# A change to a kernel

A Trainium2 kernel in Tile for eight cores. Each change is traced through the code before it is run; then its result is given, and at the end why.

## The inputs

From the reference program:

~~~python
D_MODEL = 1024
BATCH = 1
SEQ = 128
DEPTH = 1
DEC_BATCH = 1
DEC_SEQ = 512
PAST_LEN = 128
GRID_W = 64
N_HEADS = 6
HEAD_DIM = 64
V_DIM = 2 * HEAD_DIM
ATTN_QK_WIDTH = N_HEADS * 2 * HEAD_DIM
ATTN_V_WIDTH = N_HEADS * V_DIM
N_FOURIER_GROUPS = 4
FOURIER_GROUP_DIM = 64
FOURIER_WIDTH = N_FOURIER_GROUPS * FOURIER_GROUP_DIM
IN_WIDTH = 2 * ATTN_QK_WIDTH + ATTN_V_WIDTH + FOURIER_WIDTH + 2 * D_MODEL
N_EXPERTS = 16
CAPACITY_FACTOR = 2
D_FF = 2816
ROPE_THETA = 10000.0
Q_BLOCK = 128
EPS = 1e-6
SUBLN_EPS = 1e-5
N_MOD = 6
kernel_name = 'hybrid_diffusion_diffattn_fnet_ec'
_drawn_inputs = setup_float32
def setup_float32(seed: int = 0) -> dict:
    key = jax.random.key(0)
    ks = jax.random.split(key, 32)
    f32 = jnp.float32
    nrm = lambda k, shape, s: jax.random.normal(k, shape, f32) * s
    return {
        'x_prompt': nrm(ks[0], (BATCH, SEQ, D_MODEL), 1.0),
        'x_sample': nrm(ks[1], (DEC_BATCH, DEC_SEQ, D_MODEL), 1.0),
        'c': nrm(ks[2], (DEC_BATCH, D_MODEL), 1.0),
        'cache_k': nrm(ks[3], (DEC_BATCH, DEPTH, N_HEADS, PAST_LEN, 2 * HEAD_DIM), 1.0),
        'cache_v': nrm(ks[4], (DEC_BATCH, DEPTH, N_HEADS, PAST_LEN, V_DIM), 1.0),
        'c_ctx': nrm(ks[5], (D_MODEL,), 1.0),
        'w_mod': nrm(ks[6], (DEPTH, D_MODEL, N_MOD * D_MODEL), 0.5 * D_MODEL ** -0.5),
        'b_mod': nrm(ks[7], (DEPTH, N_MOD * D_MODEL), 0.02),
        'g_pre_mix': 1.0 + nrm(ks[8], (DEPTH, D_MODEL), 0.02),
        'g_post_mix': 1.0 + nrm(ks[9], (DEPTH, D_MODEL), 0.02),
        'g_pre_ffn': 1.0 + nrm(ks[10], (DEPTH, D_MODEL), 0.02),
        'g_post_ffn': 1.0 + nrm(ks[11], (DEPTH, D_MODEL), 0.02),
        'w_in': nrm(ks[12], (DEPTH, D_MODEL, IN_WIDTH), D_MODEL ** -0.5),
        'lam_q1': nrm(ks[13], (DEPTH, HEAD_DIM), 0.1),
        'lam_k1': nrm(ks[14], (DEPTH, HEAD_DIM), 0.1),
        'lam_q2': nrm(ks[15], (DEPTH, HEAD_DIM), 0.1),
        'lam_k2': nrm(ks[16], (DEPTH, HEAD_DIM), 0.1),
        'g_subln': 1.0 + nrm(ks[17], (DEPTH, V_DIM), 0.02),
        'w_proj_attn': nrm(ks[18], (DEPTH, ATTN_V_WIDTH, D_MODEL), ATTN_V_WIDTH ** -0.5),
        'w_proj_fourier': nrm(ks[19], (DEPTH, FOURIER_WIDTH, D_MODEL), FOURIER_WIDTH ** -0.5),
        'w_out': nrm(ks[20], (DEPTH, D_MODEL, D_MODEL), D_MODEL ** -0.5),
        'w_router': nrm(ks[21], (DEPTH, D_MODEL, N_EXPERTS), D_MODEL ** -0.5),
        'w_gate': nrm(ks[22], (DEPTH, N_EXPERTS, D_MODEL, D_FF), D_MODEL ** -0.5),
        'w_up': nrm(ks[23], (DEPTH, N_EXPERTS, D_MODEL, D_FF), D_MODEL ** -0.5),
        'w_down': nrm(ks[24], (DEPTH, N_EXPERTS, D_FF, D_MODEL), D_FF ** -0.5),
    }
def setup_float32(seed=0):
    import zlib
    import numpy as np
    out = dict(_drawn_inputs(seed))
    spreads = {}
    factors = {'g_post_ffn': 8.0, 'lam_k1': 2.902, 'lam_k2': 2.874, 'g_subln': 3.295}
    for name, (base, spread) in spreads.items():
        noise = np.random.default_rng([zlib.crc32(name.encode()), seed]).standard_normal(out[name].shape)
        drawn = base * np.exp(spread * noise) if base else spread * noise
        out[name] = __import__('jax').numpy.asarray(drawn.astype(out[name].dtype))
    for name, factor in factors.items():
        out[name] = (out[name] * factor).astype(out[name].dtype)
    return out
def setup_inputs():
    return {k: jnp.asarray(v).astype(jnp.bfloat16) for k, v in setup_float32(0).items()}
~~~

## The kernel

This version passes the check below. Parts that the changes do not touch are left out, as marked.

~~~python
import numpy as np
import concourse.bass as bass
from concourse import mybir
C8 = ("core_a", "core_b", "hbm")
F32 = mybir.dt.float32
BF = mybir.dt.bfloat16
ACT = mybir.ActivationFunctionType
ALU = mybir.AluOpType
AX = mybir.AxisListType
GROUPS = [list(range(8))]
NF = 2816
def input_shard_spec():
    e = (None, C8, None, None)
    return {"w_gate": e, "w_up": e, "w_down": e, "w_mod": (None, None, C8), "b_mod": (None, C8)}
def _tables():
    import ml_dtypes
    bf = ml_dtypes.bfloat16
    p = np.arange(128)
    ident = np.eye(128)
    swap = np.zeros((128, 128))
    for dst in range(128):
        i = dst % 32
        if i < 16:
            swap[dst + 16, dst] = -1.0
        else:
            swap[dst - 16, dst] = 1.0
    fr = 10000.0 ** (-(p % 16) / 16.0)
# ... lines 28 to 50 left out
def kernel(tc, ins, outs):
    nc = tc.nc
    V, S, G, T, SY = nc.vector, nc.scalar, nc.gpsimd, nc.tensor, nc.sync
# ... lines 54 to 60 left out
    def mm(out, lhsT, rhs, start, stop):
        return T.matmul(out, lhsT, rhs, start=start, stop=stop, skip_group_check=True)
    def hl(hi, lo, src, eng=None):
        S.copy(hi, src)
        V.tensor_tensor(lo, src, hi, ALU.subtract)
    wg, wu, wd = ins["w_gate"], ins["w_up"], ins["w_down"]
    last_w = []
    def wdma(out, in_):
        i = SY.dma_start(out=out, in_=in_)
        if len(last_w) >= 3:
            tc.add_manual_dep(
                i.ins, last_w[-3].ins.name, mybir.DependencyInfo(mybir.DependencyClass.Sync, mybir.DependencyReason.DATA), reason="pace"
            )
        last_w.append(i)
        return i
    import contextlib
    st = contextlib.ExitStack()
    with st:
        keep = st.enter_context(tc.sbuf_pool(name="keep", bufs=1))
        psum_st = contextlib.ExitStack()
        psum = psum_st.enter_context(tc.psum_pool(name="psum", bufs=1))
        big = st.enter_context(tc.sbuf_pool(name="big", bufs=1))
        KB = 1024
        class Zone:
            def __init__(self, lo, hi):
                self.pos, self.hi = int((lo - 16) * KB), int((hi - 16) * KB)
            def tile(self, shape, dt, name, bufs=1):
                n = int(np.prod(shape[1:])) * (4 if dt == F32 else 2)
                n = (n + 31) // 32 * 32
                off = self.pos
                self.pos += n * bufs
                assert self.pos <= self.hi, (name, self.pos, self.hi)
                if bufs == 1:
                    return big.tile(shape, dt, name=name, offset=off)
                return lambda i: big.tile(shape, dt, name=f"{name}{i}", offset=off + (i % bufs) * n)
        nbank = [0]
        def bank(name, dt=F32, b=None):
            if b is None:
                b = nbank[0] % 8
                nbank[0] += 1
            return psum.tile([128, 512 if dt == F32 else 1024], dt, name=name, tag=f"ps{b}")
        NS = 39
        slots = []
        loaded = [0]
        units = {}
        order = []
        for e in range(2):
            for u in range(11):
                order += [(e, 0, u), (e, 1, u)]
            order += [(e, 2, u) for u in range(11)]
        def free_zone(lo, hi):
            a = lo
            while a + 4 <= hi + 1e-6:
                slots.append(int((a - 16) * KB))
                a += 4
        def load(n):
            for _ in range(n):
                i = loaded[0]
                if i >= len(order):
                    return
                e, wch, u = order[i]
                t = big.tile([128, 2048], BF, name=f"w{i}", offset=slots[i] if i < NS else slots[i - NS])
                if wch == 2:
                    v = t[:].rearrange("p (a d) -> p a d", a=2)
                    wdma(v, wd[0, e, u * 256:(u + 1) * 256, :].rearrange("(p a) d -> p a d", a=2))
                else:
                    v = t[:].rearrange("p (k f) -> p k f", k=8)
                    w = wg if wch == 0 else wu
                    wdma(v, w[0, e, :, u * 256:(u + 1) * 256].rearrange("(k p) f -> p k f", p=128))
                units[e, wch, u] = v
                loaded[0] += 1
        ident = keep.tile([128, 128], F32, name="identf")
        idb = keep.tile([128, 128], BF, name="idb")
        ones = keep.tile([128, 128], F32, name="ones")
        wint = keep.tile([128, 896], BF, name="wint")
        dum = keep.tile([128, 1], F32, name="dum")
        iota = keep.tile([128, 64], F32, name="iota")
        msks = keep.tile([128, 2], F32, name="msks")
        vT = keep.tile([128, 64], F32, name="vT")
        mall = keep.tile([128, 48, 2], F32, name="mall")
        epsb = keep.tile([128, 1], F32, name="epsb")
        wr = keep.tile([128, 8, 16], BF, name="wr")
        lam = keep.tile([128, 4], F32, name="lam")
        nhalf = keep.tile([128, 5], F32, name="nhalf")
        expz = Zone(16, 26)
        a1x, g2x, s2x, xTo = [expz.tile([128, 8, 80], F32, name=n) for n in ("a1x", "g2x", "s2x", "xTo")]
        mix = Zone(26, 44.375)
        hpool = Zone(49, 89)
        xpool = Zone(99, 131)
        att = Zone(99, 131)
        four = Zone(131, 155)
        rop = Zone(155, 171)
        wpo = Zone(171, 203)
        gpay = mix.tile([128, 8, 2, 80], F32, name="gpay")
        grec = mix.tile([128, 8, 2, 80], F32, name="grec")
        opay = mix.tile([128, 8, 2, 80], BF, name="opay")
        orec = mix.tile([128, 8, 2, 80], BF, name="orec")
        kvz = Zone(44.375, 49)
        kvp = kvz.tile([128, 2, 128], BF, name="kvp")
        kvr = kvz.tile([128, 8, 2, 128], BF, name="kvr")
        man_st = contextlib.ExitStack()
        man_st.enter_context(tc.manual_schedule(engines={mybir.EngineType.PE, mybir.EngineType.DVE, mybir.EngineType.Activation, mybir.EngineType.SP}))
        vrc = keep.tile([22, 128], BF, name="vrc")
        SY.dma_start(out=vrc[0:8, :], in_=ins["c"][0].rearrange("(k p) -> k p", p=128))
        SY.dma_start(out=vrc[16:22, :], in_=ins["b_mod"][0].rearrange("(k p) -> k p", p=128))
        S.dma_start(out=vrc[8:16, :], in_=ins["c_ctx"].rearrange("(k p) -> k p", p=128))
        wm = xpool.tile([128, 8, 768], BF, name="wm")
        wmsrc = ins["w_mod"][0].rearrange("(k p) f -> p k f", p=128)
        SY.dma_start(out=wm[:, 0:4], in_=wmsrc[:, 0:4])
        S.dma_start(out=wm[:, 4:8], in_=wmsrc[:, 4:8])
        xt = xpool.tile([128, 5, 1024], BF, name="xt")
        xsrc = ins["x_sample"][0].rearrange("(i p) d -> p i d", p=128)
        SY.dma_start(out=xt[:, 0:2], in_=xsrc[:, 0:2])
        SY.dma_start(out=xt[:, 2:4], in_=xsrc[:, 2:4])
        SY.dma_start(out=xt[:, 4], in_=ins["x_prompt"][0])
        G.memset(idb[:], 0.0)
        G.affine_select(idb[:], idb[:], [[-1, 128]], ALU.not_equal, 1.0, base=0, channel_multiplier=1)
        vrow = keep.tile([48, 128], BF, name="vrow")
        G.memset(vrow[:], 0.0)
        for j, nm in enumerate(["g_pre_mix", "g_post_mix", "g_pre_ffn", "g_post_ffn"]):
            G.dma_start(out=vrow[8 * j:8 * j + 8, :], in_=ins[nm][0].rearrange("(k p) -> k p", p=128))
        G.dma_start(out=vrow[38:39, :], in_=ins["g_subln"][0:1, :])
        G.memset(ones[:], 1.0)
        G.memset(nhalf[:], -0.5)
        G.tensor_copy(ident[:], idb[:])
        win = hpool.tile([128, 5, 8, 128], BF, name="win")
        winsrc = ins["w_in"][0].rearrange("(k p) f -> p k f", p=128)
        def win_load(j, base):
            return SY.dma_start(out=win[:, j], in_=winsrc[:, :, bass.ds(pid * 128 + base, 128)])
        win_load(0, 0)
        pv = bank("pv", BF, 1)
        T.transpose(pv[:, 0:22], vrc[:], idb[0:22, 0:22])
        cnd = keep.tile([128, 22], F32, name="cnd")
        V.tensor_copy(cnd[:], pv[:, 0:22])
        ce = keep.tile([128, 16], F32, name="ce")
        S.activation(ce[:], cnd[:, 0:16], ACT.Tanh, scale=0.5)
        V.scalar_tensor_tensor(ce[:], ce[:], 1.0, cnd[:, 0:16], ALU.add, ALU.mult)
        mv = keep.tile([128, 8, 4], BF, name="mv")
        cev = ce[:].rearrange("p (s k) -> p k s", s=2)
        V.tensor_copy(mv[:, :, 0:2], cev)
        V.tensor_tensor(mv[:, :, 2:4], cev, mv[:, :, 0:2], ALU.subtract)
        pm = bank("pm", F32, 0)
        for k in range(8):
            for c in range(6):
                mm(pm[:, c * 4:c * 4 + 4], wm[:, k, c * 128:(c + 1) * 128], mv[:, k, :], k == 0 and c == 0, k == 7)
        ms = keep.tile([128, 6, 4], F32, name="ms")
        mloc = keep.tile([128, 6, 2], F32, name="mloc")
        V.tensor_copy(ms[:], pm[:, 0:24].rearrange("p (c s) -> p c s", s=4))
        V.tensor_tensor(mloc[:], ms[:, :, 0:2], ms[:, :, 2:4], ALU.add)
        mready = V.scalar_tensor_tensor(mloc[:], mloc[:], 0.5, cnd[:, 16:22].unsqueeze(2).broadcast_to([128, 6, 2]), ALU.mult, ALU.add)
        with tc.collective(replica_groups=GROUPS, shared_outs=[mall[:]], sems=1) as cc:
            cc.remote_dma_broadcast_einops(
# ... lines 213 to 215 left out
        def after(i, dep):
            tc.add_manual_dep(
                i.ins, dep.ins.name, mybir.DependencyInfo(mybir.DependencyClass.Sync, mybir.DependencyReason.DATA), reason="pace"
            )
        after(win_load(1, 768), mready)
        win_load(2, 1536)
        ck = mix.tile([128, 128], BF, name="ck")
        SY.dma_start(out=ck[:], in_=ins["cache_k"][0, 0, bass.ds(head, 1)].rearrange("o t d -> (o t) d"))
        ca = rop.tile([128, consta.shape[1]], F32, name="ca")
# ... lines 225 to 230 left out
        vhi = att.tile([128, 6, 128], BF, name="vhi")
        vlo = att.tile([128, 6, 128], BF, name="vlo")
        cb = four.tile([128, 2, 1792], BF, name="cb")
        SY.dma_start(out=cb[:], in_=d_cb[:, :].rearrange("p (a f) -> p a f", a=2))
        lamr = mix.tile([128, 4, 64], BF, name="lamr")
        for j, nm in enumerate(["lam_q1", "lam_k1", "lam_q2", "lam_k2"]):
            G.dma_start(out=lamr[:, j, :], in_=ins[nm][0:1, :].broadcast_to([128, 64]))
        wpa = wpo.tile([128, 6, 1024], BF, name="wpa")
        wpf = wpo.tile([128, 2, 1024], BF, name="wpf")
        wo = wpo.tile([128, 8, 1024], BF, name="wo")
# ... lines 241 to 243 left out
        xo = mix.tile([80, 1024], BF, name="xo")
# ... lines 245 to 250 left out
        def mod(i):
            return mall[:, 8 * i:8 * i + 8, :]
        def gv(j):
            return vT[:, 8 * j:8 * j + 8]
        ss = keep.tile([128, 5], F32, name="ss")
        junk = xpool.tile([128, 1024], BF, name="junk")
        xT = hpool.tile([128, 8, 640], BF, name="xT")
# ... lines 258 to 266 left out
        rst = keep.tile([128, 5], F32, name="rst")
        rd5 = xpool.tile([128, 5, 128], F32, name="rd5")
        rstb = four.tile([128, 640], F32, name="rstb")
# ... lines 270 to 272 left out
        gs1 = keep.tile([128, 8, 2], F32, name="gs1")
        V.tensor_scalar(gs1[:], mod(1), 1.0, None, ALU.add)
        V.tensor_tensor(gs1[:], gs1[:], gv(0).unsqueeze(2).broadcast_to([128, 8, 2]), ALU.mult)
        shm = keep.tile([128, 8, 2, 2], BF, name="shm")
        V.tensor_copy(shm[:, :, :, 0], mod(0))
        V.tensor_tensor(shm[:, :, :, 1], mod(0), shm[:, :, :, 0], ALU.subtract)
        hhi = hpool.tile([128, 8, 640], BF, name="hhi")
        hlo = hpool.tile([128, 8, 640], BF, name="hlo")
        bq, bk, bv, bp = [bank(n, F32, i) for i, n in enumerate(("bq", "bk", "bv", "bp"))]
        bsh = bank("bsh", F32, 4)
        zb = keep.tile([128, 5, 2], F32, name="zb")
        qhi = att.tile([128, 640], BF, name="qhi")
        qlo = att.tile([128, 640], BF, name="qlo")
        khi = att.tile([128, 768], BF, name="khi")
        klo = att.tile([128, 768], BF, name="klo")
        vf = four.tile([128, 5, 128], F32, name="vf")
        zff = rop.tile([128, 640], F32, name="zf", bufs=2)
        t2f = rop.tile([128, 512], F32, name="t2", bufs=2)
        zts = [zff(0), zff(1)]
        def prep(k):
            for s, sl in ((0, slice(0, 512)), (1, slice(512, 640))):
                g_ = gs1[:, k, s:s + 1]
                S.activation(hhi[:, k, sl], xT[:, k, sl], ACT.Copy, scale=g_)
                V.scalar_tensor_tensor(hlo[:, k, sl], xT[:, k, sl], g_, hhi[:, k, sl], ALU.mult, ALU.subtract)
        def qkmm(k):
            for hx in (hhi, hlo):
                f = k == 0 and hx is hhi
                l = k == 7 and hx is hlo
                mm(bq[:], win[:, 0, k], hx[:, k, 0:512], f, l)
                mm(bp[:, 0:128], win[:, 0, k], hx[:, k, 512:640], f, l)
                if hx is hhi:
                    mm(bsh[:, 0:4], win[:, 0, k], shm[:, k].rearrange("p s h -> p (s h)"), f, k == 7)
                mm(bk[:], win[:, 1, k], hx[:, k, 0:512], f, l)
                mm(bp[:, 128:256], win[:, 1, k], hx[:, k, 512:640], False, l)
                if hx is hhi:
                    mm(bsh[:, 4:8], win[:, 1, k], shm[:, k].rearrange("p s h -> p (s h)"), False, k == 7)
        def vmm(k):
            for hx in (hhi, hlo):
                f = k == 0 and hx is hhi
                l = k == 7 and hx is hlo
                mm(bv[:], win[:, 2, k], hx[:, k, 0:512], f, l)
                mm(bp[:, 256:384], win[:, 2, k], hx[:, k, 512:640], False, l)
                if hx is hhi:
                    mm(bsh[:, 8:12], win[:, 2, k], shm[:, k].rearrange("p s h -> p (s h)"), False, k == 7)
# ... lines 317 to 330 left out
        lt = mix.tile([128, 2, 64], F32, name="lt")
# ... lines 332 to 340 left out
        vz = xz.tile([128, 640], F32, name="vz")
        gef_ = xz.tile([128, 640], F32, name="ge")
        gb = {}
        def gate_mm(j, b0, b1, k0, k1):
            gb[j] = b0, b1
            for k in range(k0, k1):
                for hx in (hhi, hlo):
                    f = k == 0 and hx is hhi
                    l = k == 7 and hx is hlo
                    mm(b0, win[:, 3 + j, k], hx[:, k, 0:512], f, l)
                    mm(b1[:, 0:128], win[:, 3 + j, k], hx[:, k, 512:640], f, l)
                    if hx is hhi:
                        mm(b1[:, 128:132], win[:, 3 + j, k], shm[:, k].rearrange("p s h -> p (s h)"), False, k == 7)
        def gate_fin(j):
            ge = gef_
            b0, b1 = gb[j]
            V.reduce_sum(zb[:, 3 + j], b1[:, 128:132].rearrange("p (s h) -> p s h", s=2), axis=AX.X)
            V.tensor_scalar(zb[:, 3 + j], zb[:, 3 + j], 0.5, None, ALU.mult)
            V.tensor_tensor(ge[:, 0:512], b0, rstb[:, 0:512], ALU.mult)
            V.tensor_tensor(ge[:, 512:640], b1[:, 0:128], rstb[:, 512:640], ALU.mult)
            S.activation(gpay[:, :, j, 0:64], ge[:, 0:512].rearrange("p (s t) -> p s t", s=8), ACT.Tanh, scale=0.5, bias=zb[:, 3 + j, 0:1])
            S.activation(gpay[:, :, j, 64:80], ge[:, 512:640].rearrange("p (s t) -> p s t", s=8), ACT.Tanh, scale=0.5, bias=zb[:, 3 + j, 1:2])
        V.reduce_sum(zb[:, 0:3], bsh[:, 0:12].rearrange("p (j s h) -> p j s h", j=3, s=2), axis=AX.X)
        for j, src in enumerate((bq, bk)):
# ... lines 365 to 394 left out
        pfn = att.tile([128, 2, 640], F32, name="p", bufs=2)
        mxf = att.tile([128, 12], F32, name="mx", bufs=5)
        ahf = att.tile([128, 640], BF, name="ah", bufs=2)
        alf = att.tile([128, 640], BF, name="al", bufs=2)
        sqf = att.tile([128, 128], F32, name="sq", bufs=2)
        on = att.tile([128, 5, 128], F32, name="on")
# ... lines 401 to 405 left out
        def nkeys(qi):
            return 128 if qi == 4 else 640
        def s_mm(qi):
            qs = slice(qi * 128, qi * 128 + 128)
            sbk[qi] = bs = [apsum.tile([128, 1024], F32, name="bs", tag=f"s{c}") for c in range(2)]
# ... lines 411 to 421 left out
        def s_max(qi):
            mx, bs, nk = mxs[qi], sbk[qi], nkeys(qi)
            for c in range(2):
                V.reduce_max(mx[:, c:c + 1], bs[c][:, 384:384 + nk], axis=AX.X)
                V.tensor_scalar(mx[:, 4 + c:5 + c], mx[:, c:c + 1], -0.125, None, ALU.mult)
        def s_exp(qi, c):
            mx, bs, nk = mxs[qi], sbk[qi], nkeys(qi)
            if c == 0:
                pts[qi] = pfn(pos_[qi])
            p = pts[qi]
            if True:
                S.activation(p[:, c, 0:nk], bs[c][:, 384:384 + nk], ACT.Exp, scale=0.125, bias=mx[:, 4 + c:5 + c], accum_out=mx[:, 8 + c:9 + c])
        def s_mix(qi):
            mx, p, nk = mxs[qi], pts[qi], nkeys(qi)
            V.reciprocal(mx[:, 10:12], mx[:, 8:10])
            V.scalar_tensor_tensor(mx[:, 9:10], mx[:, 11:12], lam[:, 2:3], mx[:, 8:9], ALU.mult, ALU.mult)
            V.scalar_tensor_tensor(p[:, 0, 0:nk], p[:, 1, 0:nk], mx[:, 9:10], p[:, 0, 0:nk], ALU.mult, ALU.add)
        def a_tr(qi):
            p, nt = pts[qi], nkeys(qi) // 128
            pt = ptb[qi] = apsum.tile([128, 1024], F32, name="pt", tag="pt")
            for t in range(nt):
                T.transpose(pt[:, t * 128:(t + 1) * 128], p[:, 0, t * 128:(t + 1) * 128], ident[:])
            ahs[qi] = ahf(pos_[qi]), alf(pos_[qi])
        def a_hi(qi):
            nk = nkeys(qi)
            S.copy(ahs[qi][0][:, 0:nk], ptb[qi][:, 0:nk])
        def a_lo(qi):
            ah, al = ahs[qi]
            nk = nkeys(qi)
            V.tensor_tensor(al[:, 0:nk], ptb[qi][:, 0:nk], ah[:, 0:nk], ALU.subtract)
        pos = {}
        def a_av(qi):
            ah, al = ahs[qi]
            po = pos[qi] = apsum.tile([128, 512], F32, name="po", tag="po")
# ... lines 456 to 470 left out
        def a_fin(qi):
            mx = mxs[qi]
            V.tensor_scalar(on[:, qi], pos[qi][:, 0:128], mx[:, 10:11], mx[:, 1:2], ALU.mult, ALU.mult)
        bt = xz.tile([128, 8, 128], F32, name="bt")
        bh = four.tile([128, 5, 128], BF, name="bh")
        bl = four.tile([128, 5, 128], BF, name="bl")
        def dmm(out, terms):
            seq = []
            for idx, toff, r in terms:
                rh = cb[:, 0, 0:1536].rearrange("p (a t) -> p a t", a=3)[:, toff:toff + 2, r * 128:(r + 1) * 128]
                rl = cb[:, 1, 0:1536].rearrange("p (a t) -> p a t", a=3)[:, toff:toff + 2, r * 128:(r + 1) * 128]
                h_, l_ = (vhi[:, 5], vlo[:, 5]) if idx == 5 else (bh[:, idx], bl[:, idx])
                seq += [(h_, rh), (l_, rh), (h_, rl)]
            for n, (l, rr_) in enumerate(seq):
                mm(out, l, rr_, n == 0, n == len(seq) - 1)
        xh = four.tile([128, 2, 640], BF, name="xh")
        xl = four.tile([128, 2, 640], BF, name="xl")
        fmm = att.tile([128, 640], F32, name="fmm")
        def fft_a():
            G.tensor_tensor(bt[:, 6:8], vf[:, 0:2], vf[:, 2:4], ALU.add)
            G.tensor_tensor(bt[:, 2:4], vf[:, 0:2], vf[:, 2:4], ALU.subtract)
            G.tensor_tensor(bt[:, 0], bt[:, 6], bt[:, 7], ALU.add)
            G.tensor_tensor(bt[:, 1], bt[:, 6], bt[:, 7], ALU.subtract)
            G.tensor_tensor(bt[:, 4], vf[:, 3], vf[:, 1], ALU.subtract)
            G.tensor_copy(vhi[:, 1:6], vf[:])
            G.tensor_copy(bh[:], bt[:, 0:5])
            G.tensor_tensor(vlo[:, 1:6], vf[:], vhi[:, 1:6], ALU.subtract)
            G.tensor_tensor(bl[:], bt[:, 0:5], bh[:], ALU.subtract)
        def fft_b(r):
            terms = [[(0, 0, 0)], [(2, 0, 1), (4, 1, 1)], [(1, 0, 2)], [(2, 0, 3), (3, 1, 3)], [(5, 0, 0)]][r]
            o = apsum.tile([128, 512], F32, name="pf", tag="pf")[:, 0:256].rearrange("p (a u) -> p a u", a=2)
            dmm(o, terms)
            if r < 4:
                dsth = xh[:, :, 0:512].rearrange("p a (u r) -> p a r u", r=4)[:, :, r]
                dstl = xl[:, :, 0:512].rearrange("p a (u r) -> p a r u", r=4)[:, :, r]
            else:
                dsth, dstl = xh[:, :, 512:640], xl[:, :, 512:640]
            w = 2.0 if r == 4 else 1.0
            S.activation(dsth, o, ACT.Copy, scale=w)
            return lambda: V.scalar_tensor_tensor(dstl, o, w, dsth, ALU.mult, ALU.subtract)
        def fft_c(t0, n):
            o = apsum.tile([128, 512], F32, name="pf", tag="pf")[:, 0:n]
            sl = slice(t0, t0 + n)
            seq = []
            for a in range(2):
                cs = slice(1536 + a * 128, 1536 + a * 128 + 128)
                seq += [(cb[:, 0, cs], xh[:, a, sl]), (cb[:, 1, cs], xh[:, a, sl]), (cb[:, 0, cs], xl[:, a, sl])]
            for m, (l, r) in enumerate(seq):
                mm(o, l, r, m == 0, m == 5)
            S.activation(fmm[:, sl], o, ACT.Copy, scale=msks[:, 1:2])
# ... lines 521 to 527 left out
        gt = apsum.tile([128, 1024], F32, name="gt", tag="pt")
# ... lines 529 to 534 left out
        free_zone(49, 89)
        load(14)
        pieces = [lambda r=r: fft_b(r) for r in range(5)] + [lambda a=a: fft_c(*a) for a in ((0, 256), (256, 256), (512, 128))]
        def piece():
            if pieces:
                f = pieces.pop(0)()
                if f is not None:
                    late.append(f)
        late = []
        def flush():
            while late:
                late.pop(0)()
        for n, i in enumerate(seq_):
            nx = seq_[n + 1] if n < 4 else None
            if nx is not None:
                s_max(nx)
# ... lines 551 to 571 left out
        gsub = keep.tile([128, 1], F32, name="gsub")
        V.tensor_scalar(gsub[:], vT[:, 38:39], 1.0 - (0.8 - 0.6 * float(np.exp(0.0))), msks[:, 0:1], ALU.mult, ALU.mult)
        pay = four.tile([128, 640], F32, name="pay")
        for i0, n in ((0, 4), (4, 1)):
            pt = apsum.tile([128, 1024], F32, name="pot", tag="pt") if n == 4 else apsum.tile([128, 512], F32, name="pot", tag="pf")
            for i in range(n):
                T.transpose(pt[:, i * 128:(i + 1) * 128], on[:, i0 + i], ident[:])
            sl = slice(i0 * 128, (i0 + n) * 128)
            V.scalar_tensor_tensor(pay[:, sl], pt[:, 0:n * 128], gsub[:], fmm[:, sl], ALU.mult, ALU.add)
        for sl, d0, w in ((slice(0, 512), 0, 64), (slice(512, 640), 64, 16)):
            hi = opay[:, :, 0, d0:d0 + w]
            lo = opay[:, :, 1, d0:d0 + w]
            hl(hi, lo, pay[:, sl].rearrange("p (s t) -> p s t", s=8))
        S.activation(dum[:], opay[:, 7, 0, 64:65], ACT.Sqrt, scale=0.0)
        att_st.close()
        psum = st.enter_context(tc.psum_pool(name="psum2", bufs=1))
        pk = psum.tile([128, 1024], BF, name="pk", tag="ps1")
        T.transpose(pk[:, 0:128], khi[:, 640:768], idb[:])
        S.copy(kvp[:, 0], pk[:, 0:128])
        G.tensor_copy(kvp[:, 1], vhi[:, 5])
        with tc.collective(replica_groups=GROUPS, shared_outs=[grec[:], orec[:]], sems=2) as cc:
# ... lines 593 to 600 left out
        G.memset(epsb[:], 1e-6)
        G.iota(iota[:], [[1, 64]], base=0, channel_multiplier=0, allow_small_or_imprecise_dtypes=True)
        man_st.close()
        pxo = bank("pxo", BF)
        for k in range(8):
            T.transpose(pxo[:, k * 80:(k + 1) * 80], xo[:, k * 128:(k + 1) * 128], idb[0:80, 0:80])
        V.tensor_copy(xTo[:], pxo[:, 0:640].rearrange("p (k t) -> p k t", k=8))
        tb = keep.tile([128, 8, 2, 3], F32, name="tb")
        V.tensor_tensor(tb[:, :, :, 0], mod(2), gv(1).unsqueeze(2).broadcast_to([128, 8, 2]), ALU.mult)
        V.tensor_tensor(tb[:, :, :, 1], mod(5), gv(3).unsqueeze(2).broadcast_to([128, 8, 2]), ALU.mult)
        V.tensor_scalar(tb[:, :, :, 2], mod(4), 1.0, None, ALU.add)
        V.tensor_tensor(tb[:, :, :, 2], tb[:, :, :, 2], gv(2).unsqueeze(2).broadcast_to([128, 8, 2]), ALU.mult)
        for s, sl in ((0, slice(0, 64)), (1, slice(64, 80))):
            w = sl.stop - sl.start
            for dst, src in ((a1x, tb[:, :, s, 0]), (g2x, tb[:, :, s, 2]), (s2x, mod(3)[:, :, s])):
                G.tensor_copy(dst[:, :, sl], src.unsqueeze(2).broadcast_to([128, 8, w]))
        a2e = Zone(99, 119).tile([128, 8, 80], BF, name="a2e")
        for s, sl in ((0, slice(0, 64)), (1, slice(64, 80))):
            G.tensor_copy(a2e[:, :, sl], tb[:, :, s, 1].unsqueeze(2).broadcast_to([128, 8, sl.stop - sl.start]))
        a2r = keep.tile([80, 1024], BF, name="a2r")
        pa2 = bank("pa2", BF)
        for k in range(8):
            T.transpose(pa2[0:80, k * 128:(k + 1) * 128], a2e[:, k], idb[:])
        V.tensor_copy(a2r[:], pa2[0:80, :])
        selb = keep.tile([128, 16], F32, name="selb")
        sel = keep.tile([128, 5, 80], BF, name="sel")
        V.reduce_sum(selb[:], ident[:].rearrange("p (r j) -> p j r", r=8), axis=AX.X)
        G.memset(sel[:], 0.0)
        for g in range(5):
            G.tensor_copy(sel[:, g, g * 16:g * 16 + 16], selb[:])
        free_zone(131, 155)
        free_zone(119, 131)
        load(9)
        tok = Zone(99, 119)
        tok2 = Zone(99, 119)
        mgh = tok.tile([128, 8, 80], BF, name="mgh")
        mgl = tok.tile([128, 8, 80], BF, name="mgl")
        ta = tok.tile([128, 4, 80], F32, name="ta")
        tf = tok.tile([128, 4, 80], F32, name="tf")
        for hf in range(2):
            pa, pf = bank("pa"), bank("pfb")
            for d4 in range(4):
                dt_ = hf * 4 + d4
                ds_ = slice(dt_ * 128, dt_ * 128 + 128)
                o = slice(d4 * 80, d4 * 80 + 80)
                for e in range(6):
                    for a in range(2):
                        mm(pa[:, o], wpa[:, e, ds_], orec[:, e, a], e == 0 and a == 0, e == 5 and a == 1)
                for e in range(2):
                    for a in range(2):
                        mm(pf[:, o], wpf[:, e, ds_], orec[:, 6 + e, a], e == 0 and a == 0, e == 1 and a == 1)
            h4 = slice(hf * 4, hf * 4 + 4)
            V.scalar_tensor_tensor(ta[:], grec[:, h4, 0], 1.0, pa[:, 0:320].rearrange("p (k t) -> p k t", k=4), ALU.add, ALU.mult)
            V.scalar_tensor_tensor(tf[:], grec[:, h4, 1], 1.0, pf[:, 0:320].rearrange("p (k t) -> p k t", k=4), ALU.add, ALU.mult)
            V.tensor_tensor(ta[:], ta[:], tf[:], ALU.add)
            S.activation(mgh[:, h4], ta[:], ACT.Copy, scale=0.5)
            V.scalar_tensor_tensor(mgl[:, h4], ta[:], 0.5, mgh[:, h4], ALU.mult, ALU.subtract)
        ya = tok.tile([128, 8, 80], F32, name="ya")
        ysq = tok.tile([128, 8, 80], F32, name="ysq")
        pys = [bank("py"), bank("py")]
        for k in range(8):
            for e in range(8):
                o = pys[e // 4][:, (e % 4) * 80:(e % 4) * 80 + 80]
                mm(o, wo[:, k, e * 128:(e + 1) * 128], mgh[:, k], k == 0 and e % 4 == 0, False)
                mm(o, wo[:, k, e * 128:(e + 1) * 128], mgl[:, k], False, k == 7)
        def tt2(out, in0, in1, op):
            V.tensor_tensor(out[:, 0:5], in0[:, 0:5], in1[:, 0:5], op)
            G.tensor_tensor(out[:, 5:8], in0[:, 5:8], in1[:, 5:8], op)
        r2_ = []
        def norm_rstd(name):
            b = bank("pn")
            for k in range(8):
                mm(b[:, 0:80], ones[:], ysq[:, k], k == 0, k == 7)
            r = tok.tile([128, 80], F32, name=name)
            S.activation(r[:], b[:, 0:80], ACT.Sqrt, scale=1.0 / 1024, bias=epsb[:])
            V.reciprocal(r[:], r[:])
            r2_.insert(0, r)
            return r[:].unsqueeze(1).broadcast_to([128, 8, 80])
        for hf in range(2):
            h4 = slice(hf * 4, hf * 4 + 4)
            v = pys[hf][:, 0:320].rearrange("p (k t) -> p k t", k=4)
            S.activation(ysq[:, h4], v, ACT.Square)
            V.tensor_tensor(ya[:, h4], v, a1x[:, h4], ALU.mult)
        free_zone(171, 203)
        load(8)
        r1 = norm_rstd("r1")
        x1 = Zone(116.25, 119).tile([128, 8, 80], F32, name="x1")
        tt2(ya, ya, r1, ALU.mult)
        tt2(x1, xTo, ya, ALU.add)
        S.activation(ysq[:, 0:5], x1[:, 0:5], ACT.Square)
        S.activation(ysq[:, 5:8], x1[:, 5:8], ACT.Square)
        tt2(ya, x1, g2x, ALU.mult)
        r2 = norm_rstd("r2")
        S.activation(dum[:], r2_[0][:, 0:1], ACT.Exp)
        h2b = keep.tile([128, 8, 80], BF, name="h2b")
        h2l = tok.tile([128, 8, 80], BF, name="h2l")
        tt2(ya, ya, r2, ALU.mult)
        tt2(ya, ya, s2x, ALU.add)
        for ks in (slice(0, 5), slice(5, 8)):
            S.copy(h2b[:, ks], ya[:, ks])
        tt2(h2l, ya, h2b, ALU.subtract)
        free_zone(26, 44.375)
        free_zone(16, 26)
        load(6)
        h2r = tok2.tile([80, 1024], BF, name="h2r")
        ph = bank("ph", BF)
        for k in range(8):
            T.transpose(ph[0:80, k * 128:(k + 1) * 128], h2b[:, k], idb[:])
        pl = bank("pl")
        for a, hx in enumerate((h2b, h2l)):
            for k in range(8):
                mm(pl[0:80, 0:16], hx[:, k], wr[:, k], a == 0 and k == 0, a == 1 and k == 7)
        sm = keep.tile([80, 2], F32, name="sm")
        ex = keep.tile([80, 16], F32, name="ex")
        apay = keep.tile([80, 16], F32, name="apay")
        V.reduce_max(sm[:, 0:1], pl[0:80, 0:16], axis=AX.X, negate=True)
        S.activation(ex[:], pl[0:80, 0:16], ACT.Exp, bias=sm[:, 0:1], accum_out=sm[:, 1:2])
        V.reciprocal(sm[:, 1:2], sm[:, 1:2])
        V.tensor_scalar(apay[:], ex[:], sm[:, 1:2], None, ALU.mult)
        S.copy(h2r[:, 0:512], ph[0:80, 0:512])
        V.tensor_copy(h2r[:, 512:1024], ph[0:80, 512:1024])
        S.activation(dum[0:80], ex[:, 0:1], ACT.Silu)
        x1r = keep.tile([80, 1024], F32, name="x1r")
        for hf in range(2):
            px1 = bank("px1")
            for k4 in range(4):
                T.transpose(px1[0:80, k4 * 128:(k4 + 1) * 128], x1[:, hf * 4 + k4], ident[:])
            S.copy(x1r[:, hf * 512:hf * 512 + 512], px1[0:80, :])
        a1 = keep.tile([128, 5, 2], F32, name="a1")
        h2g = tok2.tile([128, 5, 1024], BF, name="h2g")
        with tc.collective(replica_groups=GROUPS, shared_outs=[a1[:], h2g[:], kvr[:]], sems=3) as cc:
            cc.remote_dma_broadcast_einops(
                a1[:], apay[:].rearrange("p (s e) -> p s e", e=2), remote_sem=cc.sems[0], rearrange="R (g p) S e -> S (R p) g e", sizes={"p": 16}
            )
            cc.wait_inc(cc.sems[0], 16, acquire=[a1[:]])
            cc.remote_dma_broadcast_einops(h2g[:], h2r[:], remote_sem=cc.sems[1], repeat="R (g p) f -> S (R p) g f", sizes={"p": 16})
            cc.wait_inc(cc.sems[1], 16, acquire=[h2g[:]])
            cc.remote_dma_broadcast_einops(
                kvr[:].rearrange("p s a t -> p s (a t)"), kvp[:].rearrange("p a t -> p (a t)"), remote_sem=cc.sems[2], repeat="R p f -> S p R f"
            )
            cc.wait_inc(cc.sems[2], 16, acquire=[kvr[:]])
        xe = keep.tile([128, 8, 2, 80], BF, name="xe")
        pg = [keep.tile([80, 5, 128], BF, name=f"pg{e}") for e in range(2)]
        rank = keep.tile([128, 5, 2], F32, name="rank")
        rd = tok2.tile([128, 2, 5, 128], F32, name="rd")
        prows = []
        jkb = bank("jkb")
        for e in range(2):
            idv = ident[:].unsqueeze(1).broadcast_to([128, 5, 128])
            V.tensor_tensor(rd[:, e], idv, a1[:, :, e].unsqueeze(2).broadcast_to([128, 5, 128]), ALU.mult)
            pr = bank("prow"), bank("prp")
            mm(pr[0][:], ones[:], rd[:, e, 0:4].rearrange("p a b -> p (a b)"), True, True)
            mm(pr[1][:, 0:128], ones[:], rd[:, e, 4], True, True)
            prows.append(pr)
        oh = tok2.tile([128, 4, 2, 64], BF, name="oh")
        ohp = tok2.tile([128, 2, 16], BF, name="ohp")
        for e in range(2):
            for g in range(4):
                V.scalar_tensor_tensor(jkb[:], prows[e][0][:], a1[:, g, e:e + 1], wint[:, (3 - g) * 128:(3 - g) * 128 + 512], ALU.subtract, ALU.is_ge, accum_out=rank[:, g, e:e + 1])
            V.scalar_tensor_tensor(jkb[:, 0:128], prows[e][1][:, 0:128], a1[:, 4, e:e + 1], wint[:, 384:512], ALU.subtract, ALU.is_ge, accum_out=rank[:, 4, e:e + 1])
            V.tensor_tensor(oh[:, :, e], iota[:].unsqueeze(1).broadcast_to([128, 4, 64]), rank[:, 0:4, e].unsqueeze(2).broadcast_to([128, 4, 64]), ALU.is_equal)
        V.tensor_tensor(ohp[:], iota[:, 0:16].unsqueeze(1).broadcast_to([128, 2, 16]), rank[:, 4].unsqueeze(2).broadcast_to([128, 2, 16]), ALU.is_equal)
        for hf in range(2):
            pxe = bank("pxe")
            for k4 in range(4):
                ks = slice((hf * 4 + k4) * 128, (hf * 4 + k4 + 1) * 128)
                for g in range(4):
                    mm(pxe[:, k4 * 128:(k4 + 1) * 128], h2g[:, g, ks], oh[:, g].rearrange("p e s -> p (e s)"), g == 0, g == 3)
            pv4 = pxe[:].rearrange("p (k e s) -> p k e s", k=4, e=2)
            for e in range(2):
                (S.copy if e else V.tensor_copy)(xe[:, hf * 4:hf * 4 + 4, e, 0:64], pv4[:, :, e])
        pxp = bank("pxp")
        for k in range(8):
            mm(pxp[:, k * 32:k * 32 + 32], h2g[:, 4, k * 128:(k + 1) * 128], ohp[:].rearrange("p e s -> p (e s)"), True, True)
        for e in range(2):
            (S.copy if e else V.tensor_copy)(xe[:, :, e, 64:80], pxp[:, 0:256].rearrange("p (k e s) -> p k e s", k=8, e=2)[:, :, e])
        ohg = tok2.tile([128, 4, 2, 64], BF, name="ohg")
        for e in range(2):
            G.tensor_tensor(ohg[:, :, e], oh[:, :, e], a1[:, 0:4, e].unsqueeze(2).broadcast_to([128, 4, 64]), ALU.mult)
        ohgp = tok2.tile([128, 2, 16], BF, name="ohgp")
        G.tensor_tensor(ohgp[:], ohp[:], a1[:, 4].unsqueeze(2).broadcast_to([128, 2, 16]), ALU.mult)
        for e in range(2):
            pt = bank("ptg", BF)
            for g in range(4):
                T.transpose(pt[0:64, g * 128:(g + 1) * 128], ohg[:, g, e], idb[:])
            V.tensor_copy(pg[e][0:64, 0:4].rearrange("s g t -> s (g t)"), pt[0:64, 0:512])
            pt2 = bank("ptg2", BF)
            T.transpose(pt2[64:80, 0:128], ohgp[:, e], idb[:])
            V.tensor_copy(pg[e][64:80, 4], pt2[64:80, 0:128])
        for h in range(6):
            SY.dma_start(out=outs[2][0, 0, h], in_=kvr[:, h, 0])
            SY.dma_start(out=outs[3][0, 0, h], in_=kvr[:, h, 1])
        load(4)
        fp = Zone(99, 119)
        ye = [fp.tile([80, 1024], BF, name=f"ye{e}") for e in range(2)]
        hidf = fp.tile([128, 22, 80], BF, name="hid", bufs=2)
        sgf = fp.tile([128, 480], F32, name="sg", bufs=2)
        yT = [fp.tile([128, 8, 80], BF, name=f"yT{e}") for e in range(2)]
        groups = [(0, 6), (6, 12), (12, 18), (18, 22)]
        nsg = 0
        cps = [Zone(195, 203).tile([128, 5, 512], BF, name="cp0"), Zone(187, 195).tile([128, 5, 512], BF, name="cp1")]
        crs = [Zone(26, 31).tile([128, 5, 512], BF, name="cr0"), Zone(31, 36).tile([128, 5, 512], BF, name="cr1")]
        cbank = {}
        def combine(e, hf):
            for g in range(5):
                if e == 0:
                    cbank[hf, g] = bank("pcb", F32, ((0, 1, 6, 7, 2), (3, 4, 5, 0, 1))[hf][g])
                rs = slice(0, 64) if g < 4 else slice(64, 80)
                mm(cbank[hf, g][:], pg[e][rs, g], ye[e][rs, hf * 512:hf * 512 + 512], e == 0, e == 1)
                if e == 1:
                    (V.tensor_copy if (g + hf) % 2 else S.copy)(cps[hf][:, g], cbank[hf, g][:])
        for e in range(2):
            hid = hidf(e)
            for gi, (j0, j1) in enumerate(groups):
                n = (j1 - j0) * 80
                bg, bu = bank("bg", F32, 2 * (nsg % 2)), bank("bu", F32, 2 * (nsg % 2) + 1)
                for b, wch in ((bg, 0), (bu, 1)):
                    for j in range(j0, j1):
                        jj, a = j // 2, j % 2
                        o = slice((j - j0) * 80, (j - j0 + 1) * 80)
                        for k in range(8):
                            w = units[e, wch, jj][:, k].rearrange("p (c a) -> p a c", a=2)
                            mm(b[:, o], w[:, a], xe[:, k, e], k == 0, k == 7)
                sg = sgf(nsg)
                nsg += 1
                S.activation(sg[:, 0:n], bg[:, 0:n], ACT.Silu)
                V.tensor_tensor(hid[:, j0:j1].rearrange("p j t -> p (j t)"), sg[:, 0:n], bu[:, 0:n], ALU.mult)
                load(j1 - j0)
                if e == 1 and gi == 0:
                    pt = bank("pyt", BF, 6)
                    for k in range(8):
                        T.transpose(pt[0:80, k * 128:(k + 1) * 128], yT[0][:, k], idb[:])
                    S.copy(ye[0][:, 0:512], pt[0:80, 0:512])
                    V.tensor_copy(ye[0][:, 512:1024], pt[0:80, 512:1024])
            if e == 1:
                combine(0, 0)
            pd = [bank("pd", F32, 4), bank("pd", F32, 5)]
            seq = [(jj, 0, 8) for jj in range(11)] if e == 0 else [(jj, 0, 8) for jj in range(8)] + [(jj, h, h + 4) for h in (0, 4) for jj in range(8, 11)]
            for jj, d0, d1 in seq:
                for a in range(2):
                    for d in range(d0, d1):
                        mm(pd[d // 4][:, (d % 4) * 80:(d % 4) * 80 + 80], units[e, 2, jj][:, a, d * 128:(d + 1) * 128], hid[:, jj * 2 + a], jj == 0 and a == 0 and d % 4 == 0, jj == 10 and a == 1)
            load(11)
            for hf in range(2):
                (V.tensor_copy if hf else S.copy)(yT[e][:, hf * 4:hf * 4 + 4], pd[hf][:, 0:320].rearrange("p (k t) -> p k t", k=4))
        for hf in range(2):
            pt = bank("pyt", BF, 4 + hf)
            for k in range(4):
                T.transpose(pt[0:80, k * 128:(k + 1) * 128], yT[1][:, hf * 4 + k], idb[:])
            (V.tensor_copy if hf else S.copy)(ye[1][:, hf * 512:hf * 512 + 512], pt[0:80, 0:512])
        fp = Zone(49, 81)
        combine(1, 0)
        combine(0, 1)
        combine(1, 1)
        with tc.collective(replica_groups=GROUPS, shared_outs=[crs[0][:], crs[1][:]], sems=2) as cc:
            for hf in range(2):
# ... lines 857 to 859 left out
                cc.wait_inc(cc.sems[hf], 16, acquire=[crs[hf][:]])
        S.activation(dum[:], cps[1][:, 4, 0:1], ACT.Sqrt, scale=0.0)
        y2 = fp.tile([80, 2, 512], F32, name="y2")
        y2q = fp.tile([80, 512], F32, name="y2q")
        sq = fp.tile([80, 2], F32, name="sq")
        r3 = fp.tile([80, 2], F32, name="r3")
        fr = fp.tile([80, 2, 512], BF, name="fr")
        fin = fp.tile([80, 2, 8, 512], BF, name="fin")
        for hf in range(2):
            b = bank("psm", F32, 6 + hf)
            for g in range(5):
                mm(b[0:80, :], sel[:, g], crs[hf][:, g], g == 0, g == 4)
            S.activation(y2q[:], b[0:80, :], ACT.Square, accum_out=sq[:, hf:hf + 1])
            if hf == 0:
                V.tensor_scalar(r3[:, 0:1], sq[:, 0:1], 1.0 / 1024, 1e-6, ALU.mult, ALU.add)
            else:
                S.activation(r3[:, 1:2], sq[:, 1:2], ACT.Sqrt, scale=1.0 / 1024, bias=r3[:, 0:1])
            V.tensor_tensor(y2[:, hf], b[0:80, :], a2r[:, hf * 512:hf * 512 + 512], ALU.mult)
        V.reciprocal(r3[:, 1:2], r3[:, 1:2])
        for hf in range(2):
# ... lines 880 to 884 left out
        for hf in range(2):
            ds_ = slice(hf * 512, hf * 512 + 512)
            SY.dma_start(out=outs[1][0].rearrange("(r p) d -> p r d", r=8)[:, :, ds_], in_=fin[0:64, hf])
            S.dma_start(out=outs[0][0].rearrange("(r p) d -> p r d", r=8)[:, :, ds_], in_=fin[64:80, hf])
~~~

## The check

Each version is built for the chip and then run in the instruction-level simulator with its race detector on. The run must end, and the outputs must be finite and agree with the reference within bounds. A version can fail by a data race, a semaphore race, a deadlock, NaN or inf, wrong values, a read of memory that it has not written, or a refusal by the build. The simulator fills memory that was never written with NaN and refuses most reads of bytes that still belong to an earlier tile. Tile gives a tile its slot at its first write; tiles of one tag take their slots in the order in which the code first writes them, while other ready work may be reordered; a deadlock over slots is found when the kernel is built.

## Change 1, to the kernel above

~~~diff
--- before.py
+++ after.py
@@ -73,6 +73,8 @@
             )
         last_w.append(i)
         return i
+    def dep(i, j):
+        tc.add_manual_dep(i.ins, j.ins.name, mybir.DependencyInfo(mybir.DependencyClass.Sync, mybir.DependencyReason.DATA), reason="order")
     import contextlib
     st = contextlib.ExitStack()
     with st:
@@ -667,12 +669,20 @@
             V.tensor_tensor(out[:, 0:5], in0[:, 0:5], in1[:, 0:5], op)
             G.tensor_tensor(out[:, 5:8], in0[:, 5:8], in1[:, 5:8], op)
         r2_ = []
-        def norm_rstd(name):
+        def warm(n, after):
+            b = bank("warm")
+            for _ in range(n):
+                i = mm(b[:, 0:128], idb[:], idb[:], True, True)
+                dep(i, after)
+        def norm_rstd(name, nw):
             b = bank("pn")
             for k in range(8):
-                mm(b[:, 0:80], ones[:], ysq[:, k], k == 0, k == 7)
+                i = mm(b[:, 0:80], ones[:], ysq[:, k], k == 0, k == 7)
+            warm(nw, i)
             r = tok.tile([128, 80], F32, name=name)
             S.activation(r[:], b[:, 0:80], ACT.Sqrt, scale=1.0 / 1024, bias=epsb[:])
+            if name == "r2":
+                S.activation(dum[:], r[:, 0:1], ACT.Exp)
             V.reciprocal(r[:], r[:])
             r2_.insert(0, r)
             return r[:].unsqueeze(1).broadcast_to([128, 8, 80])
@@ -683,15 +693,14 @@
             V.tensor_tensor(ya[:, h4], v, a1x[:, h4], ALU.mult)
         free_zone(171, 203)
         load(8)
-        r1 = norm_rstd("r1")
+        r1 = norm_rstd("r1", 46)
         x1 = Zone(116.25, 119).tile([128, 8, 80], F32, name="x1")
         tt2(ya, ya, r1, ALU.mult)
         tt2(x1, xTo, ya, ALU.add)
         S.activation(ysq[:, 0:5], x1[:, 0:5], ACT.Square)
         S.activation(ysq[:, 5:8], x1[:, 5:8], ACT.Square)
         tt2(ya, x1, g2x, ALU.mult)
-        r2 = norm_rstd("r2")
-        S.activation(dum[:], r2_[0][:, 0:1], ACT.Exp)
+        r2 = norm_rstd("r2", 74)
         h2b = keep.tile([128, 8, 80], BF, name="h2b")
         h2l = tok.tile([128, 8, 80], BF, name="h2l")
         tt2(ya, ya, r2, ALU.mult)
@@ -701,7 +710,7 @@
         tt2(h2l, ya, h2b, ALU.subtract)
         free_zone(26, 44.375)
         free_zone(16, 26)
-        load(6)
+        load(3)
         h2r = tok2.tile([80, 1024], BF, name="h2r")
         ph = bank("ph", BF)
         for k in range(8):
@@ -709,7 +718,7 @@
         pl = bank("pl")
         for a, hx in enumerate((h2b, h2l)):
             for k in range(8):
-                mm(pl[0:80, 0:16], hx[:, k], wr[:, k], a == 0 and k == 0, a == 1 and k == 7)
+                plast = mm(pl[0:80, 0:16], hx[:, k], wr[:, k], a == 0 and k == 0, a == 1 and k == 7)
         sm = keep.tile([80, 2], F32, name="sm")
         ex = keep.tile([80, 16], F32, name="ex")
         apay = keep.tile([80, 16], F32, name="apay")
@@ -724,8 +733,10 @@
         for hf in range(2):
             px1 = bank("px1")
             for k4 in range(4):
-                T.transpose(px1[0:80, k4 * 128:(k4 + 1) * 128], x1[:, hf * 4 + k4], ident[:])
+                xlast = T.transpose(px1[0:80, k4 * 128:(k4 + 1) * 128], x1[:, hf * 4 + k4], ident[:])
+                dep(xlast, plast)
             S.copy(x1r[:, hf * 512:hf * 512 + 512], px1[0:80, :])
+        warm(16, xlast)
         a1 = keep.tile([128, 5, 2], F32, name="a1")
         h2g = tok2.tile([128, 5, 1024], BF, name="h2g")
         with tc.collective(replica_groups=GROUPS, shared_outs=[a1[:], h2g[:], kvr[:]], sems=3) as cc:
@@ -743,23 +754,51 @@
         pg = [keep.tile([80, 5, 128], BF, name=f"pg{e}") for e in range(2)]
         rank = keep.tile([128, 5, 2], F32, name="rank")
         rd = tok2.tile([128, 2, 5, 128], F32, name="rd")
-        prows = []
+        pr0, pr1 = (bank("prow"), bank("prp")), (bank("prow"), bank("prp"))
         jkb = bank("jkb")
-        for e in range(2):
-            idv = ident[:].unsqueeze(1).broadcast_to([128, 5, 128])
-            V.tensor_tensor(rd[:, e], idv, a1[:, :, e].unsqueeze(2).broadcast_to([128, 5, 128]), ALU.mult)
-            pr = bank("prow"), bank("prp")
-            mm(pr[0][:], ones[:], rd[:, e, 0:4].rearrange("p a b -> p (a b)"), True, True)
-            mm(pr[1][:, 0:128], ones[:], rd[:, e, 4], True, True)
-            prows.append(pr)
+        gs = [slice(0, 2), slice(2, 4), slice(4, 5)]
+        for sl in gs:
+            n = sl.stop - sl.start
+            i = V.tensor_tensor(rd[:, 0, sl], ident[:].unsqueeze(1).broadcast_to([128, n, 128]), a1[:, sl, 0].unsqueeze(2).broadcast_to([128, n, 128]), ALU.mult)
+            if sl.start == 0:
+                rdfirst = i
+        for g in (4, 0, 1, 2, 3):
+            S.activation(rd[:, 1, g], ident[:], ACT.Copy, scale=a1[:, g, 1:2])
+        for sl in gs[:2]:
+            mm(pr0[0][:, sl.start * 128:sl.stop * 128], ones[:], rd[:, 0, sl].rearrange("p a b -> p (a b)"), True, True)
+        mm(pr0[1][:, 0:128], ones[:], rd[:, 0, 4], True, True)
+        mm(pr1[1][:, 0:128], ones[:], rd[:, 1, 4], True, True)
+        prlast = mm(pr1[0][:], ones[:], rd[:, 1, 0:4].rearrange("p a b -> p (a b)"), True, True)
+        warm(76, prlast)
+        row1 = Zone(24, 26).tile([128, 512], F32, name="row1")
+        row1p = Zone(97, 98).tile([128, 128], F32, name="row1p")
+        gj = Zone(42, 43).tile([128, 512], BF, name="gj")
+        S.copy(row1p[:], pr1[1][:, 0:128])
+        S.copy(row1[:], pr1[0][:])
         oh = tok2.tile([128, 4, 2, 64], BF, name="oh")
         ohp = tok2.tile([128, 2, 16], BF, name="ohp")
+        def cnt(eng, junk, src, g, e):
+            n = 512 if g < 4 else 128
+            w0 = (3 - g) * 128 if g < 4 else 384
+            eng.scalar_tensor_tensor(junk, src, a1[:, g, e:e + 1], wint[:, w0:w0 + n], ALU.subtract, ALU.is_ge, accum_out=rank[:, g, e:e + 1])
+        def onehot(eng, g0, g1, e):
+            eng.tensor_tensor(oh[:, g0:g1, e], iota[:].unsqueeze(1).broadcast_to([128, g1 - g0, 64]), rank[:, g0:g1, e].unsqueeze(2).broadcast_to([128, g1 - g0, 64]), ALU.is_equal)
+        cnt(G, gj[:, 0:128], row1p[:], 4, 1)
+        for g in (2, 3):
+            cnt(G, gj[:], row1[:], g, 1)
+        for g in range(4):
+            cnt(V, jkb[:], pr0[0][:], g, 0)
+        cnt(V, jkb[:, 0:128], pr0[1][:, 0:128], 4, 0)
+        onehot(V, 0, 4, 0)
+        V.tensor_tensor(ohp[:], iota[:, 0:16].unsqueeze(1).broadcast_to([128, 2, 16]), rank[:, 4].unsqueeze(2).broadcast_to([128, 2, 16]), ALU.is_equal)
+        for g in range(2):
+            cnt(V, jkb[:], row1[:], g, 1)
+        onehot(V, 0, 4, 1)
+        pxp = bank("pxp")
+        for k in range(8):
+            mm(pxp[:, k * 32:k * 32 + 32], h2g[:, 4, k * 128:(k + 1) * 128], ohp[:].rearrange("p e s -> p (e s)"), True, True)
         for e in range(2):
-            for g in range(4):
-                V.scalar_tensor_tensor(jkb[:], prows[e][0][:], a1[:, g, e:e + 1], wint[:, (3 - g) * 128:(3 - g) * 128 + 512], ALU.subtract, ALU.is_ge, accum_out=rank[:, g, e:e + 1])
-            V.scalar_tensor_tensor(jkb[:, 0:128], prows[e][1][:, 0:128], a1[:, 4, e:e + 1], wint[:, 384:512], ALU.subtract, ALU.is_ge, accum_out=rank[:, 4, e:e + 1])
-            V.tensor_tensor(oh[:, :, e], iota[:].unsqueeze(1).broadcast_to([128, 4, 64]), rank[:, 0:4, e].unsqueeze(2).broadcast_to([128, 4, 64]), ALU.is_equal)
-        V.tensor_tensor(ohp[:], iota[:, 0:16].unsqueeze(1).broadcast_to([128, 2, 16]), rank[:, 4].unsqueeze(2).broadcast_to([128, 2, 16]), ALU.is_equal)
+            S.copy(xe[:, :, e, 64:80], pxp[:, 0:256].rearrange("p (k e s) -> p k e s", k=8, e=2)[:, :, e])
         for hf in range(2):
             pxe = bank("pxe")
             for k4 in range(4):
@@ -769,11 +808,6 @@
             pv4 = pxe[:].rearrange("p (k e s) -> p k e s", k=4, e=2)
             for e in range(2):
                 (S.copy if e else V.tensor_copy)(xe[:, hf * 4:hf * 4 + 4, e, 0:64], pv4[:, :, e])
-        pxp = bank("pxp")
-        for k in range(8):
-            mm(pxp[:, k * 32:k * 32 + 32], h2g[:, 4, k * 128:(k + 1) * 128], ohp[:].rearrange("p e s -> p (e s)"), True, True)
-        for e in range(2):
-            (S.copy if e else V.tensor_copy)(xe[:, :, e, 64:80], pxp[:, 0:256].rearrange("p (k e s) -> p k e s", k=8, e=2)[:, :, e])
         ohg = tok2.tile([128, 4, 2, 64], BF, name="ohg")
         for e in range(2):
             G.tensor_tensor(ohg[:, :, e], oh[:, :, e], a1[:, 0:4, e].unsqueeze(2).broadcast_to([128, 4, 64]), ALU.mult)
@@ -790,6 +824,10 @@
         for h in range(6):
             SY.dma_start(out=outs[2][0, 0, h], in_=kvr[:, h, 0])
             SY.dma_start(out=outs[3][0, 0, h], in_=kvr[:, h, 1])
+        n0 = len(last_w)
+        load(3)
+        for i in last_w[n0:]:
+            dep(i, rdfirst)
         load(4)
         fp = Zone(99, 119)
         ye = [fp.tile([80, 1024], BF, name=f"ye{e}") for e in range(2)]
~~~

### Trace

1. Hunks, in order.
   - `dep(i, j)`: a Sync edge from `j` to `i`.
   - `warm(n, after)`: one `bank("warm")`, n identity matmuls. `norm_rstd(name, nw)` calls it, and the `dum` Exp moves inside.
   - The two `norm_rstd` calls take 46 and 74.
   - `load(6)` becomes `load(3)`.
   - `plast` and `xlast` are named, `dep(xlast, plast)` is added, and `warm(16, xlast)`.
   - Rank block: `pr0`, `pr1`, `rd` split over V and S, `warm(76, prlast)`, new tiles `row1`, `row1p`, `gj`, counting on G and V, and `pxp` moved ahead of `pxe`.
   - The old `pxp` block is removed.
   - A `load(3)` with edges to `rdfirst` precedes `load(4)`.

2. Names. Does `dep` clash with the parameter of `after(i, dep)`? That parameter is local, and `warm`'s parameter `after` hides the function only inside `warm`, which calls only `bank`, `mm` and `dep`. `mm` returns `T.matmul(...)`, and `.ins` is already read from DMA and Vector results. `prows` has no reader left. `rdfirst` is set when `sl.start == 0`, the first trip of `gs`. Names resolve.

3. PSUM rotation, counting pxo as 0: pa2 1; pa/pf 2,3,4,5; py 6,7; pn 0; warm 1; pn 2; warm 3; ph 4; pl 5; px1 6,7; warm 0; pr0 1,2; pr1 3,4; jkb 5; warm 6; pxp 7; pxe 0,1; ptg 2, ptg2 3, ptg 4, ptg2 5. Could one tile need a tag whose holder waits on it?
   - pr1[1] on 4 follows ph, whose readers are the `h2r` copies, before the collective.
   - jkb on 5 follows pl, read by reduce_max and Exp.
   - The second pxe on 1 follows pr0[0], last read by `cnt(V, ..., 3, 0)`; that needs only a1 and wint.
   - ptg on 2 and 4 follows pr0[1] and pr1[1], both consumed before `ohp`. The last ptg2 on 5 follows jkb, done before `onehot(V, 0, 4, 1)`.

   Every holder finishes on earlier work, so no slot cycle. The left-out lines may shift the offset, which only relabels the tags; fixed-number banks come later and wait for the same finished tiles.

4. Warm matmuls. Each writes `b[:, 0:128]` with start and stop true, reading `idb`, written at the top. The tile is never read. By the Trainium skill's PSUM page, `first_mm` clears bits over the whole bank, but each warm tile has its own tag slot, so no open group loses bits. The Sync edges run from an earlier PE matmul to later ones, so no loop forms. `dep(xlast, plast)`: plast needs h2b and h2l, which need x1; the transposes need x1. Nothing before plast needs px1.

5. `dum` Exp: `r` is the square root at this point, before the in-place reciprocal. Is the read ordered against `V.reciprocal(r[:], r[:])`? Both touch the tracked tile `r`, so a write-after-read edge follows. The value is an rms of x1, a small number; its exp is finite and `dum` reaches no output.

6. Loads. Totals, with the left-out `load(2)`: 2+14+9+8=33, then 3 gives w33..w35, 3 gives w36..w38, 4 gives w39..w42; before it was 33+6+4=43 as well. `n0` = 36, so `last_w[36:]` is exactly w36, w37, w38. Can w36 waiting on rdfirst stall something rdfirst needs? rdfirst needs a1, which comes from apay and the broadcast, and none of these needs a weight after w35. The pace edge makes w39 follow w36; nothing loops back. w39 reuses slot 0 in both versions and waits for w0's readers, the first expert group, which need w0..w5 only.

7. New tiles.
   - `row1`: Zone(24,26), 512*4=2048 bytes, exactly 2 KiB. Weight slots from `free_zone(16, 26)` are 16-20 and 20-24, since 24+4 exceeds 26. The earlier tile there is `xTo`, 23.5-26, last read by `tt2(x1, xTo, ya)`, before the router and so before row1.
   - `gj`: Zone(42,43), 1024 bytes. `free_zone(26, 44.375)` gives 26, 30, 34, 38, ending at 42. The mix sum puts the old tile `xo` at 41.75-43.75, read by the pxo transposes long before.
   - `row1p`: Zone(97,98), 512 bytes. The printed zones end at 89 and resume at 99; `xz` lies in left-out lines. NS = 39 against 33 printed slots leaves six unseen, consistent with 155-171 and 89-97, which would leave 97 clear. The exact lines are left out.

8. `rd` coverage. e=0: V writes groups 0-1, 2-3, 4. e=1: S writes 4,0,1,2,3, as `ACT.Copy` with a [128,1] scale, the form that `prep` uses. The matmuls to pr0[0] fill columns 0:256 and 256:512; pr0[1] 0:128; pr1[1] 0:128; pr1[0] all 512. Does the second start=True in pr0[0] spoil the first half? It clears bits, not data, and neither half accumulates later. Values: identity times a1 is exact on either engine, so self-differences remain as before.

9. `rank`. G writes [4,1], [2,1], [3,1]; V writes 0..3 and 4 for e=0, then [0,1] and [1,1]. All ten columns are written once. `ohp` reads rank[:,4] both columns: V's 4,0 and G's 4,1 precede it in the code. `onehot(V,0,4,1)` reads 0:4 of e=1: all four precede it. Windows: g=0 384:896, g=2 128:640, g=3 0:512, within wint's 896. The edges are tracked across engines.

10. GpSimd legality. Does G touch PSUM, which the Trainium skill's PSUM page forbids? Its inputs are `row1p`, `row1`, `a1`, `wint`, its outputs `gj` and `rank`, all SBUF; the copies out of pr1 are on S. Whether GpSimd accepts `scalar_tensor_tensor` with `accum_out` the Trainium skill does not say. The accumulator is F32; only the discarded elementwise result is bf16. This remains an open point. Partitions are each core's own, so no cross-core stale read arises. V's `row1` count has two SBUF inputs, both starting at partition 0.

11. pxp moved: it reads h2g group 4 and ohp, both ready; columns k*32 over 256, each start and stop. `xe[:, :, e, 64:80]` is now written by S for both e, and pxe fills 0:64, so xe is complete before the expert matmuls.

12. Weighing. No race, cycle or unwritten read follows from the printed lines. The riskiest new access is G's counting; `S.copy(row1[:], pr1[0][:])` closes the memory side by keeping it off PSUM, and instruction support is the residual doubt (H). `row1p` at 97 rests partly on unseen lines. The forecast is a pass.

Verdict before the run: it passes the check (chance of passing: 75 in 100).

### Result

The version was refused by the build.

~~~text
ValueError: I-1754: Engine Pool is invalid for TensorScalarPtr instruction. Must be DVE. A scalar_tensor_tensor runs only on the Vector engine (DVE), and the compiler refuses the program. Use nc.vector.scalar_tensor_tensor
~~~

## Trying a fix

The message says that a scalar_tensor_tensor with a pointer scalar was built for the Pool engine, while the instruction exists only on the Vector engine. In change 1 `cnt` calls `eng.scalar_tensor_tensor`, and two lines pass `G`: `cnt(G, gj[:, 0:128], row1p[:], 4, 1)` and `cnt(G, gj[:], row1[:], g, 1)` for g 2 and 3. Step 10 left exactly this support open. SBUF operands do not help, since the opcode itself is refused. A repair can issue these three counts on `V`. Keeping `row1`, `row1p` and `gj` leaves their arithmetic and the early release of the pr1 banks as the change wrote them. Splitting a count into several Pool operations would add tiles and further instruction forms. No other printed line issues this instruction on `G`.

~~~diff
--- before.py
+++ after.py
@@ -784,7 +784,7 @@
         def onehot(eng, g0, g1, e):
             eng.tensor_tensor(oh[:, g0:g1, e], iota[:].unsqueeze(1).broadcast_to([128, g1 - g0, 64]), rank[:, g0:g1, e].unsqueeze(2).broadcast_to([128, g1 - g0, 64]), ALU.is_equal)
-        cnt(G, gj[:, 0:128], row1p[:], 4, 1)
+        cnt(V, gj[:, 0:128], row1p[:], 4, 1)
         for g in (2, 3):
-            cnt(G, gj[:], row1[:], g, 1)
+            cnt(V, gj[:], row1[:], g, 1)
         for g in range(4):
             cnt(V, jkb[:], pr0[0][:], g, 0)
~~~

All ten counts are then on the Vector engine and each column of `rank` is still written once. The junk value is 0 or 1, exact in bf16, and both SBUF inputs start at partition 0. No tile or bank is added, so the space totals stand. The remaining risk is a second fault hidden by the refusal, in the placed tiles at 24, 42 and 97 or the added edges; the printed lines show none, so a pass is likely. Chance of passing: 84 in 100.

The patched version passed the check.

The run confirms that, with the three counts on `V`, the version builds and passes; the patched version was not run on a chip. The patch cures the fault. It gives up the sharing of the counts between GpSimd and the Vector engine, so that `V` now issues all ten. The copies into `row1` and `row1p` and the tile `gj` stay, though no GpSimd count needs them. No other printed place needs mending.

## Why change 1 failed

The deciding rule is the message's own: "A scalar_tensor_tensor runs only on the Vector engine (DVE)". It concerns the engine that issues the instruction, whatever memory holds the operands, so `S.copy(row1[:], pr1[0][:])` could not satisfy it. Before the change the counts were written directly as `V.scalar_tensor_tensor`, with no engine argument through which `G` could reach them.

On a chip. The build refuses this version, so no program exists and nothing reaches a chip.

The trace in hindsight. Step 10 raised the deciding question, whether GpSimd accepts `scalar_tensor_tensor` with `accum_out`, and left it with "This remains an open point". The printed code gave a warning: in the kernel before the change every printed `scalar_tensor_tensor` is on `V`, while `G` is given `tensor_tensor`, `tensor_copy`, `memset`, `affine_select`, `iota` and DMAs. Step 12 named G's counting as the riskiest new access and instruction support as its doubt, but still forecast a pass.

Step 7 ended on a guess about unseen zones for `row1p`. The patched version keeps that tile at 97, and the check accepted it there. The step's figure of 33 printed slots recounts correctly: 10, 6, 3, 8, 4 and 2.

Step 3 numbers the banks as if `pxo` took 0. The patched version keeps the same `bank` order and builds, so no slot cycle came of it.

To carry over. When a change hands an instruction to another engine through a helper's engine argument, check that the engine supports that instruction before checking its memories; a `scalar_tensor_tensor` is accepted on the Vector engine alone.
